# A change to a kernel

A Trainium2 kernel in raw Bass. Each change is traced through the code before it is run; then its result is given, and at the end why.

## The inputs

From the reference program:

~~~python
D_MODEL = 1024
BATCH = 1
SEQ = 256
DEPTH = 1
D_MIX = D_MODEL
LRU_WIDTH = D_MIX // 4
LRU_BLOCKS = 4
LRU_CONV = 4
LRU_C = 8.0
HG_HEADS = 4
HG_DK = 64
HG_DV = 64
HG_CHUNK = 64
ATT_HEADS = 8
ATT_HD = 64
MOBA_BLOCK = 256
MOBA_TOPK = 3
Q_BLOCK = 64
D_FF = 4 * D_MODEL
EPS = 1e-6
NEG = -1e30
TINY = 1e-30
SPLITS = (LRU_WIDTH, LRU_WIDTH,
          HG_HEADS * HG_DK, HG_HEADS * HG_DK, HG_HEADS * HG_DV, HG_HEADS * HG_DV,
          ATT_HEADS * ATT_HD, ATT_HEADS * ATT_HD, ATT_HEADS * ATT_HD)
D_IN = sum(SPLITS)
D_OUT_CAT = LRU_WIDTH + HG_HEADS * HG_DV + ATT_HEADS * ATT_HD
GLA_HEADS = 4
GLA_DK = 128
GLA_DV = 256
GLA_RANK = 16
GLA_TAU = 16.0
GLA_CHUNK = 64
GLA_QK = GLA_HEADS * GLA_DK
GLA_V = GLA_HEADS * GLA_DV
SGU_GROUPS = 8
SGU_CH = D_MODEL // SGU_GROUPS
SGU_W = SGU_GROUPS * SGU_CH
SGU_CHUNK = 128
PEER_HEADS = 8
PEER_NKEYS = 128
PEER_NEXP = PEER_NKEYS * PEER_NKEYS
PEER_DQ = 256
PEER_TOPK = 16
PEER_BLOCK = 128
IN_WIDTH = sum(IN_SIZES)
def setup_inputs(seed=0):
    out = dict(first_inputs(seed))
    for name, value in second_inputs(seed + 1).items():
        if name != "x":
            out[name + "_2"] = value
    return out
def setup_inputs(seed=0):
    import zlib
    import numpy as np
    out = dict(_drawn_inputs(seed))
    spreads = {}
    factors = {'lru_ba': 8.0,
     'lru_bx': 8.0,
     'hg_norm_w': 4.724,
     'lru_out_norm': 2.936,
     'b_ada_2': 4.011,
     'norm1_w_2': 8.0,
     'b_alpha_2': 8.0,
     'gla_norm_w_2': 8.0,
     'sgu_ln_w_2': 8.0,
     'sgu_ln_b_2': 8.0,
     'sgu_b_2': 8.0,
     'norm2_w_2': 8.0,
     'peer_w_q_2': 8.0,
     'peer_keys1_2': 8.0,
     'peer_keys2_2': 8.0,
     'peer_down_2': 8.0,
     'peer_up_2': 8.0,
     'final_norm_w_2': 2.818}
    for name, (base, spread) in spreads.items():
        noise = np.random.default_rng([zlib.crc32(name.encode()), seed]).standard_normal(out[name].shape)
        drawn = base * np.exp(spread * noise) if base else spread * noise
        out[name] = __import__('jax').numpy.asarray(drawn.astype(out[name].dtype))
    for name, factor in factors.items():
        out[name] = (out[name] * factor).astype(out[name].dtype)
    return out
~~~

## The kernel

This version passes the check below. Parts that the changes do not touch are left out, as marked.

~~~python
import concourse.bass as bass
from concourse import mybir
from concourse.alu_op_type import AluOpType as ALU
from contextlib import ExitStack
import numpy as np
F32 = mybir.dt.float32
F32R = mybir.dt.float32r
U32 = mybir.dt.uint32
BF16 = mybir.dt.bfloat16
ACT = mybir.ActivationFunctionType
AX = mybir.AxisListType
P = 128
D = 1024
T = 256
TT = T // P
KC = D // P
EPS = 1e-6
TINY = 1e-30
NEXP_ROWS = 128
R = 4
N_IN_F, N_IN_M, N_WOUT, N_FFN, N_IN2_F, N_IN2_M, N_WOUT2, N_WQ, N_PEER = 8, 8, 8, 32, 8, 48, 8, 16, NEXP_ROWS
T_IN_F = 0
T_IN_M = T_IN_F + N_IN_F
T_IN_QK = T_IN_M + N_IN_M
T_WOUT = T_IN_QK + N_IN_F
T_FFN = T_WOUT + N_WOUT
T_IN2_F = T_FFN + 2 * N_FFN
T_IN2_M = T_IN2_F + N_IN2_F
T_WOUT2 = T_IN2_M + N_IN2_M
# ... lines 30 to 36 left out
ADA_IN_FFN = 12
GROUPS = ["mix_T", "in_M", "y_T", "wout", "mlp_T", "ffn", "in2_T", "m_sv", "m_su", "m_v", "m_r",
# ... lines 39 to 42 left out
def acc_freed(group, bank):
    before = GROUPS[:GROUPS.index(group)]
    if not before or group == "peer":
        return None
    if group == "in_M":
        return (("turned_lo", turn("mix", 4, 1)), ("gy_done", 1), ("ri_done", 1), ("ld_done", 1))[bank]
    if group == "wout":
# ... lines 50 to 60 stand in the diff
def acc_filled(group, bank):
    before = GROUPS[:GROUPS.index(group)]
    return sum(4 if g in TRANSPOSES else 3 for g in before) + bank + 1
# ... lines 64 to 83 stand in the diff
def scaled_at(name, n):
    return 2 * SCALED.index(name) + n
def squared(name, n=2):
    return 2 * SQUARES.index(name) + n
def rooted(name):
    return ROOTS.index(name) + 1
# ... lines 90 to 96 left out
    def sync(self):
        self.eng.wait_ge(self.sem, self.n)
def build(nc, x, stream, ada, cols, rows, lru_w, hgmask, causal, alibi, iota, walr, wup, sguw, keys, out):
    ctx = ExitStack()
    with ctx:
        def sb(name, shape, dt=F32):
            return ctx.enter_context(nc.sbuf_tensor(name, shape, dt))
        sems = {}
        def S(name):
            if name not in sems:
                sems[name] = ctx.enter_context(nc.semaphore(name))
            return sems[name]
# ... lines 109 to 116 stand in the diff
        xs = sb("xs", [P, TT * D])
        ident = sb("ident", [P, P])
        col = sb("col", [P, NCOLS])
        st = sb("st", [P, 64])
        mod = sb("mod", [P, 32])
        arena = sb("arena", [P, 32768])
        xres = xs[:, :].rearrange("p (a d) -> p a d", a=TT)
# ... lines 124 to 131 left out
        def take(n, *dims):
            a = arena[:, top[0]:top[0] + n]
            top[0] += n
            assert top[0] <= 32768, top[0]
            if len(dims) == 2:
                a = a.rearrange("p (a b) -> p a b", a=dims[0])
            if len(dims) == 3:
                a = a.rearrange("p (a b c) -> p a b c", a=dims[0], b=dims[1])
            return a
        xn = take(2048, TT, D)
        xg = take(2048, KC, T)
        tmp = take(1024)
        ones = take(128)
        neghalf, sil, one = st[:, 48:56], st[:, 56:64], st[:, 46:47]
        gate1 = take(1024)
# ... lines 147 to 154 left out
        tiny = take(16)
# ... lines 156 to 159 left out
        att = take(1024, 8, P)
# ... lines 161 to 171 left out
        qk = take(2048, 8, T)
# ... lines 173 to 175 left out
        def ada_sum(g):
            if g in (0, 1, 8, 9):
                return gate2[:, (g % 2) * 512:(g % 2 + 1) * 512]
            if g >= 10:
                return tmp[:, (g % 2) * 512:(g % 2 + 1) * 512]
            return ada_late[:, (g - 2) * 512:(g - 1) * 512]
        hkf, hqf, h1f, h2f = (t_.rearrange("p a b -> p (a b)") for t_ in (hk, hq, h1, h2))
        AT = take(1536, 12, P)
        go = take(2048, TT, D)
# ... lines 185 to 188 left out
        wal = take(128, KC, 16)
        wupt = t1.rearrange("p a b -> p (a b)")[0:16, 0:512]
# ... lines 191 to 196 stand in the diff
        ky = take(256, 2, P)
        scs = take(4096, 32, P)
# ... lines 199 to 210 left out
        tiu = take(256, 16, 16)
        t1f = take(256, 16, 16)
# ... lines 213 to 224 stand in the diff
        def tot_copy(h):
            return h1f if h == 1 else h2f[:, TOT_AT[h]:TOT_AT[h] + 512 // h]
        def c_(name, j=None, n=1):
            a, b = COLS[name]
            return col[:, a:b] if j is None else col[:, a + j:a + j + n]
        def s_(k, n=2):
            return st[:, 2 * k:2 * k + n]
        in2_sq = st[:, 40:44]
        SS = dict(mix=0, lru=1, att=2, mlp=3, fin=4, n1=5, sgm=6, sgv=7, n2=8, last=9, sgs=10)
        RS_AT = 12
        raw_full = [S(f"raw_full{s}") for s in range(R)]
        ada_full = [S(f"ada_full{s}") for s in range(R)]
        hi_done, lo_done, tile_used = S("hi_done"), S("lo_done"), S("tile_used")
        acc_ready = S("acc_ready")
# ... lines 239 to 241 left out
        def _(sp):
            def tile(slot, row, free):
                if free is not None:
                    sp.wait_ge(lo_done, free)
                sp.dma_start(raw[:, slot, :], stream[bass.ds(row, P), :]).then_inc(raw_full[slot], 16)
# ... lines 247 to 279 left out
            first = ADA_IN_FFN + R + 26
            with sp.Fori(0, 6) as i:
                for u in range(R):
                    for n in (first + 2 * u, first + 2 * u + 1):
# ... lines 284 to 293 stand in the diff
                .then_inc(S("consts2_in"), 16)
# ... lines 295 to 303 stand in the diff
            for n in range(T_WOUT2 + 4, T_WOUT2 + 8):
                tile(n % R, n * P, n - R + 1)
            for n in range(ADA_FIRST + R, ADA_FIRST + R + 2):
                ada_tile(n)
            for n in range(T_WQ, T_WQ + 8):
# ... lines 309 to 311 left out
                if n == T_WQ + 2:
                    sp.wait_ge(S("ada_rows"), 2)
                    sp.dma_start(gate2, rows[:, 6 * D:7 * D].to_broadcast([P, D])).then_inc(S("gate2_b"), 16)
            sp.wait_ge(S("unturned"), scaled_at("wq", 2))
# ... lines 316 to 338 left out
        def _(pool):
# ... lines 340 to 343 left out
            def los(a, b):
                with pool.Fori(0, (b - a) // R) as i:
                    for u in range(R):
                        lo((a + u) % R, i * R + (a + u + 1))
                for n in range(b - (b - a) % R, b):
                    lo(n % R, n + 1)
            own = Steps(pool, S("pool_steps"))
            def rs(name, tt=None):
                a = 2 * (RS_AT + SS[name])
                return st[:, a:a + 2] if tt is None else st[:, a + tt:a + tt + 1]
            def root(sem, count, total, dst, scale):
                pool.wait_ge(sem, count)
                own(nc.gpsimd.tensor_scalar(dst, total, scale, EPS, ALU.mult, ALU.add))
                own.sync()
                nc.gpsimd.tensor_tensor(dst, dst, neghalf[:, 0:dst.shape[-1]], ALU.pow).then_inc(S("roots"), 1)
# ... lines 359 to 368 left out
            root(S("hg_ss"), 1, hss, hrs, 1.0 / 64)
            lo(T_WOUT % R, T_WOUT + 1)
# ... lines 371 to 382 stand in the diff
            los(T_IN2_M + 40 + R - 1, T_WQ + 1)
            root(S("squares"), squared("wq", 1), s_(SS["n2"])[:, 0:1], rs("n2", 0), 1.0 / D)
            lo((T_WQ + 1) % R, T_WQ + 2)
            root(S("squares"), squared("wq", 2), s_(SS["n2"])[:, 1:2], rs("n2", 1), 1.0 / D)
            pool.wait_ge(S("unturned"), scaled_at("wq", 2))
# ... lines 388 to 396 left out
                nc.gpsimd.tensor_tensor(dst, dst, neghalf[:, 0:1], ALU.pow).then_inc(S("roots"), 1)
        @block.scalar
        def _(act):
            def hi(slot, group, used):
                act.wait_ge(raw_full[slot], group * 16 + 16)
                if used is not None:
                    act.wait_ge(tile_used, used)
                nc.scalar.activation(whi[:, slot, :], raw[:, slot, :], ACT.Copy).then_inc(hi_done, 1)
            def his(a, b):
                with act.Fori(0, (b - a) // R) as i:
                    for u in range(R):
                        hi((a + u) % R, i + (a + u) // R, i * R + (a + u + 1 - R))
                upper_of(b - (b - a) % R, b)
            def upper_of(a, b):
                for n in range(a, b):
                    hi(n % R, n // R, n + 1 - R)
            own = Steps(act, S("act_steps"))
            def rs(name, tt):
                a = 2 * (RS_AT + SS[name]) + tt
                return st[:, a:a + 1]
            def sums(src, tt, n, scratch, dst, done):
                nc.scalar.activation(scratch[:, tt, 0:n], src, ACT.Square, accum_out=dst[:, tt:tt + 1])\
                    .then_inc(done, 1)
            def halves(b):
                return [(2 * b + j, bank[b][:, j * T:(j + 1) * T]) for j in range(2)]
            def upper(group, gains=None, first=0, banks=range(4)):
                for b in banks:
                    act.wait_ge(acc_ready, acc_filled(group, b))
                    if gains is None:
                        last = nc.scalar.activation(xh[:, 2 * b:2 * b + 2, :],
                                                    bank[first + b][:, :].rearrange("p (a t) -> p a t", a=2), ACT.Copy)
# ... lines 428 to 433 stand in the diff
                    act.wait_ge(acc_ready, acc_filled(group, 2 * pair + 1))
                    for k, src in halves(2 * pair + 1):
                        own(nc.scalar.activation(src, src, ACT.Identity, scale=gains[:, k:k + 1], bias=shifts[:, k:k + 1]))
                    act.wait_ge(S("affine"), n_affine + pair + 1)
                    own.sync()
                    for b in (2 * pair, 2 * pair + 1):
                        nc.scalar.activation(xh[:, 2 * b:2 * b + 2, :],
                                             bank[b][:, :].rearrange("p (a t) -> p a t", a=2), ACT.Copy)\
                            .then_inc(S("turned_hi"), 1)
# ... lines 443 to 566 left out
            def unit(slot, used, n):
# ... lines 568 to 572 left out
                nc.scalar.activation(w_, u_, ACT.Square).then_inc(S("ffn_act"), 1)
            def units(base, count):
# ... lines 575 to 582 left out
                with act.Fori(0, (count - 2) // 2) as j:
                    for u in range(2):
                        unit(u, j * 4 + (base + 4 + 2 * u), j * 2 + (3 + u))
                        his_of(j, 2 + u)
# ... lines 587 to 602 stand in the diff
                        act.wait_ge(acc_ready, acc_filled(group, b))
                    else:
                        act.wait_ge(tile_used, tiles_end)
                    extra = {} if sum_to is None else dict(accum_out=sum_to[:, b:b + 1])
# ... lines 607 to 615 stand in the diff
                nc.scalar.activation(xn[:, tt, :], msv[:, tt, :], ACT.Square, bias=s_(SS["sgm"])[:, tt:tt + 1],
                                     accum_out=s_(SS["sgv"])[:, tt:tt + 1]).then_inc(S("squares"), 1)
# ... lines 618 to 622 left out
            nc.scalar.activation(t1, t1, ACT.Ln, bias=1.0).then_inc(S("z_ln"), 1)
# ... lines 624 to 626 left out
            nc.scalar.activation(t3, t1, ACT.Exp, scale=-1.0 / 16).then_inc(S("g_dec"), 1)
# ... lines 628 to 658 left out
            act.wait_ge(S("roots"), rooted("wq0"))
            act.wait_ge(S("squares"), squared("wq", 1))
            nc.scalar.activation(xn[:, 0, :], xres[:, 0, :], ACT.Copy, scale=rs("n2", 0)).then_inc(S("unturned"), 1)
            act.wait_ge(S("x3_done"), 4)
# ... lines 663 to 669 stand in the diff
                k = i * R if i is not None else 0
                act.wait_ge(tile_used, k + (T_PEER + c + 1))
# ... lines 672 to 707 left out
            act.wait_ge(S("weighted"), 2 + N_PEER)
# ... lines 709 to 713 left out
            for b in range(4):
                act.wait_ge(S("x4_done"), b + 1)
                at = (b // 2, slice((b % 2) * 512, (b % 2 + 1) * 512))
                nc.scalar.activation(last_sq[:, at[0], at[1]], xres[:, at[0], at[1]], ACT.Square,
# ... lines 718 to 724 stand in the diff
                        pe.wait_ge(S("turned_lo"), turn(turned, 4, k // 2 + 1))
                    h_, l_ = whi[:, slot, k * P:(k + 1) * P], wlo[:, slot, k * P:(k + 1) * P]
# ... lines 727 to 732 stand in the diff
                pe.wait_ge(lo_done, count)
                start = start or group is not None
                for b in banks:
                    tt, half = b // 2, b % 2
# ... lines 737 to 744 left out
                    if used and b == banks[-1]:
                        last.then_inc(tile_used, 1)
                    elif final:
                        last.then_inc(acc_ready, 1)
            def m_group(a, group, turned=None, before=lambda k: None, within={}):
                for k in range(KC):
# ... lines 751 to 753 left out
                    def part(**kw):
                        m_tile((a + k) % R, a + k + 1, xh[:, k, :], xl[:, k, :], group if k == 0 else None,
                               final=(k == KC - 1), **kw)
# ... lines 757 to 762 left out
            def m_group_by_halves(a, group, twice, turned=None, before_last=lambda: None):
                def tile(k, **kw):
                    m_tile((a + k) % R, a + k + 1, xh[:, k, :], xl[:, k, :], final=(k == KC - 1), **kw)
                for k in range(KC):
                    if turned and k % 2 == 0:
                        pe.wait_ge(S("turned_lo"), turn(turned, 4, k // 2 + 1))
                    if k < KC - twice:
                        tile(k, group=group if k == 0 else None)
                    else:
                        tile(k, banks=(0, 1), used=False)
                for k in range(KC - twice, KC):
# ... lines 774 to 779 stand in the diff
                        pe.wait_ge(S(f"x_in{tt}"), 16)
                    elif name == "mlp":
                        pe.wait_ge(S("x1_done"), 2 * tt + 2)
                    else:
                        pe.wait_ge(S("unturned"), scaled_at(name, tt + 1))
# ... lines 785 to 841 left out
                f_tile(n % R, n + 1, bank[4 + n % 2][:, 0:T], None if n else "mix")
# ... lines 843 to 846 left out
            m_group(T_IN_M, "in_M",
                    before=lambda k: level_scores(k - 1) if k else None, within={KC - 1: lambda: level_scores(7)})
            def ada_columns(g):
                pe.wait_ge(ada_used, 4 * (g + 1))
                for j in range(4):
                    last = nc.tensor.matmul(bank[7][:, 4 * g + j:4 * g + j + 1], ada_sum(g)[:, j * P:(j + 1) * P], one,
                                            start=True, stop=True)
# ... lines 854 to 860 stand in the diff
                pe.wait_ge(S("in_f"), N_IN_F + 4 * (h // 2 // 2) + 2 * (h // 2 % 2) + 2)
                if h and h < 6:
# ... lines 863 to 963 left out
            for g in range(2):
# ... lines 965 to 1004 stand in the diff
                                        alT, start=True, stop=True)
# ... lines 1006 to 1047 left out
                f_tile((T_WQ + n) % R, T_WQ + n + 1, bank[4 + n][:, 0:T], None if n else "wq")
# ... lines 1049 to 1099 left out
            def expert_m(c, i, **kw):
                k = i * R if i is not None else 0
                pe.wait_ge(S("u_lo"), k + (c + 1))
                m_tile(c % R, k + (T_UP + c + 1), xh[:, c % R, :], xl[:, c % R, :], **kw)
# ... lines 1104 to 1106 left out
            with pe.Fori(0, HALF // R - 1) as i:
                for u in range(R):
                    weights4(HALF + R + u, i)
                    expert_m(R + u, i)
# ... lines 1111 to 1119 stand in the diff
            tst, tsc, ttt, stt = nc.vector.tensor_tensor, nc.vector.tensor_scalar, nc.vector.tensor_tensor, \
                nc.vector.scalar_tensor_tensor
            def rs(name, tt):
                a = 2 * (RS_AT + SS[name]) + tt
                return st[:, a:a + 1]
            def turned(name, gains, first=0):
                for b in range(4):
                    v.wait_ge(S("turned_hi"), turn(name, 4, b + 1))
# ... lines 1128 to 1130 left out
                    else:
                        for j in range(2):
                            k = 2 * b + j
# ... lines 1134 to 1139 stand in the diff
                    for j in range(2):
                        k = 2 * b + j
                        src = bank[b][:, j * T:(j + 1) * T]
                        last = tsc(src, src, gains[:, k:k + 1], shifts[:, k:k + 1], ALU.mult, ALU.add)
                    last.then_inc(S("affine"), 1)
                turned(name, None)
            def ada_tile(n):
# ... lines 1147 to 1152 left out
                if g in (8, 9) and m == 3:
                    v.wait_ge(S("ada_cols"), g - 7)
                for j in range(2):
                    k = 2 * m + j
                    src = w_[:, j * 512:(j + 1) * 512]
# ... lines 1158 to 1165 left out
                        own.sync()
            def gate_row(g, gate, rows_in):
# ... lines 1168 to 1174 stand in the diff
                else:
                    v.wait_ge(tile_used, tiles_end)
            v.wait_ge(S("col_in"), 16)
            stt(tiny[:, 0:2], c_("lam"), -1.0, c_("lam"), ALU.mult, ALU.max).then_inc(S("lam_abs"), 1)
# ... lines 1179 to 1183 left out
            ttt(sil, sil, c_("c"), ALU.mult).then_inc(S("sil_done"), 1)
            v.wait_ge(S("sil_done"), 1)
            def in_f(n):
                v.wait_ge(tile_used, n + 1 if n < N_IN_F else T_IN_QK + n - N_IN_F + 1)
                k = F_ORDER[n]
                d_, src = zF[:, k, :], bank[4 + n % 2][:, 0:T]
# ... lines 1190 to 1399 left out
            def x_half(b):
                return xres[:, b // 2, (b % 2) * 512:(b % 2 + 1) * 512]
            for b in range(4):
                filled("wout", b, T_FFN)
                ttt(x_half(b), x_half(b), bank[b][:, :], ALU.add).then_inc(S("x1_done"), 1)
            turned("mlp", c_("mlp"))
            v.wait_ge(S("squares"), squared("mlp"))
# ... lines 1407 to 1409 left out
            for i in range(N_FFN):
                v.wait_ge(S("ffn_act"), i + 1)
                if i >= 2:
                    v.wait_ge(tile_used, T_FFN + 2 * i - 1)
                ttt(ul[:, i % 2, :], bank[4 + i % 2][:, T:2 * T], uh[:, i % 2, :].bitcast(F32), ALU.subtract)\
# ... lines 1415 to 1466 stand in the diff
                for b in range(4):
                    filled(group, b, tiles_end)
                    nc.vector.tensor_copy(dst[:, b // 2, (b % 2) * 512:(b % 2 + 1) * 512], bank[b][:, :])\
                        .then_inc(S(done), 1)
# ... lines 1471 to 1474 left out
            stt(t1, t2, -1.0, t2, ALU.mult, ALU.max).then_inc(S("z_abs"), 1)
# ... lines 1476 to 1478 left out
            tsc(s_(SS["sgm"]), s_(SS["sgm"]), -1.0 / D, None, ALU.mult).then_inc(S("sg_mean"), 1)
# ... lines 1480 to 1637 left out
                nc.vector.tensor_copy(picks[:, j, :], bank[6][:, j * T:(j + 1) * T]).then_inc(S("weighted"), 1)
# ... lines 1639 to 1711 left out
def columns(v_):
    return v_.reshape(-1, P).T
# ... lines 1714 to 1718 left out
def kernel(**inputs):
# ... lines 1720 to 1723 left out
    at = np.cumsum([0, 512, 512, 1024, 1024, 16, 1024, 1024, 1024, 1024])
    q2, k2, v2, r2, alr, su, sv, ga, gb = (w_in2[:, at[j]:at[j + 1]] for j in range(9))
# ... lines 1726 to 1738 left out
    hg = a["hg_norm_w"][0]
    b_ada = a["b_ada_2"][0].reshape(6, D)
    w_ada = a["w_ada_2"][0].reshape(4, 2, P, 6, 2, 512)[:, :, :, [0, 1, 3, 4, 2, 5]]
    w_ada = w_ada.transpose(3, 4, 0, 2, 1, 5).reshape(N_ADA * P, D)
    cols = np.concatenate([
# ... lines 1744 to 1750 stand in the diff
                           a["final_norm_w_2"], b_ada[2], b_ada[5]])[None]
    lru = [a[n][0].reshape(2, 2, 64, 64).transpose(1, 2, 0, 3).reshape(P, 128) for n in ("lru_wa", "lru_wx")]
# ... lines 1753 to 1782 left out
~~~

## The check

Each version is built for the chip and then run in the instruction-level simulator with its race detector on. The run must end, and the outputs must be finite and agree with the reference within bounds. A version can fail by a data race, a semaphore race, a deadlock, NaN or inf, wrong values, a read of memory that it has not written, or a refusal by the build. The simulator fills memory that was never written with NaN and refuses most reads of bytes that still belong to an earlier tile. The race detector takes semaphore waits and drains, with what follows from them, as order. Queue order serves between TensorE's matmuls and transposes, except in the row-tile case below; on another engine it does not order a compute instruction's write after an earlier compute instruction's read, whatever the distance. It also counts as data races, when nothing orders them, two engines on one PSUM bank and 32-partition quadrant, reads included; two matmuls from different row tiles of one tiling mode into one bank and quadrant; and two Pool instructions in which different Q7 cores both read or both write the same 16 partitions, the cores being counted from each operand's start partition. A wait on an engine's compute instruction covers its earlier compute instructions. Most reads of SBUF or PSUM bytes last written under another tensor's name are refused, padding included.

## Change 1, to the kernel above

~~~diff
--- before.py
+++ after.py
@@ -50,11 +50,11 @@
         return (("turned_lo", turn("y", 4, 1)), ("turned_lo", turn("y", 4, 2)), ("a_raw", 6), ("a_pT", 6))[bank]
     last = before[-1]
     if last == "in2_T":
-        return "xg_out", bank + 1
+        return "qk_out", (7, 6, 6, 8)[bank]
     if group == "merged_T":
         return "go_done", 1
     if group == "in2_T":
-        return "unturned", scaled_at("in2", bank // 2 + 1)
+        return "ffn_lo", N_FFN
     if last == "merged_T":
         return "unturned", scaled_at("merged", bank // 2 + 1)
     return ("turned_lo", turn(last[:-2], 4, bank + 1)) if last in TRANSPOSES else (READ_OUT[last], bank + 1)
@@ -64,20 +64,26 @@
 COLS = {}
 _at = 0
 for _name, _n in [("mix", 8), ("mlp", 8), ("n1", 8), ("n2", 8), ("ygain", 8), ("bada", 32), ("c", 8),
-                  ("convw", 8), ("convb", 2), ("ba", 2), ("bx", 2), ("lam", 2), ("balpha", 4), ("sgb", 8)]:
+                  ("convw", 8), ("wfin", 8), ("convb", 2), ("ba", 2), ("bx", 2), ("lam", 2), ("balpha", 4), ("sgb", 8)]:
     COLS[_name] = (_at, _at + _n)
     _at += _n
 NCOLS = _at
+ROW_BANK = {8: 3, 9: 3, 10: 6, 11: 7}
+IN2_BANK = [0, 1, 2, 0, 1, 2, 0, 3]
+SHIFTS = dict(in2=1)
 LEVELS = [1, 2, 4, 8, 16, 32, 64]
 TOT_AT = {2: 0, 4: 256, 8: 384, 16: 448, 32: 480, 64: 496}
 F_ORDER = [0, 1, 2, 3, 6, 7, 4, 5, 8, 12, 9, 13, 10, 14, 11, 15]
 Y_BANKS = [0, 1, 4, 5]
+T_BANKS = dict(in2_T=[4, 5, 6, 7], merged_T=[4, 5, 6, 7], wq_T=[4, 5, 7, 0])
+def turn_bank(group, b):
+    return T_BANKS[group][b]
 PAIRS = [(a, b) for a in range(16) for b in range(16) if (a + 1) * (b + 1) <= 16]
 NPAIR = len(PAIRS)
-TURNS = ["mix", "y", "mlp", "in2", "merged", "wq"]
-SCALED = ["in2", "merged", "wq"]
+TURNS = ["mix", "y", "mlp", "in2", "in2n", "merged", "wq"]
+SCALED = ["merged", "wq"]
 SQUARES = ["mix", "lru", "att", "mlp", "fin", "sgv", "wq"]
-ROOTS = ["mix", "hg", "lru", "att", "fin0", "in20", "fin1", "in21", "sgv", "gla", "wq0", "wq1",
+ROOTS = ["mix", "hg", "lru", "att", "in2", "fin", "sgv", "gla", "wq0", "wq1",
          "last0", "last1"]
 def turn(name, per, n):
     return per * TURNS.index(name) + n
@@ -109,8 +115,9 @@
         raw = sb("raw", [P, R, 1024])
         whi = sb("whi", [P, R, 1024], F32R)
         wlo = sb("wlo", [P, R, 1024], F32R)
-        xh = sb("xh", [P, KC, T], F32R)
-        xl = sb("xl", [P, KC, T], F32R)
+        xhs = sb("xhs", [P, KC, T + 2], F32R)
+        xls = sb("xls", [P, KC, T + 2], F32R)
+        xh, xl = xhs[:, :, 0:T], xls[:, :, 0:T]
         ua = sb("ua", [P, 2, T])
         uh = sb("uh", [P, 2, T], F32R)
         ul = sb("ul", [P, 2, T], F32R)
@@ -191,6 +198,7 @@
         alT = t1.rearrange("p a b -> p (a b)")[0:16, 512:768]
         gss, grs = take(8), take(8)
         gain = take(16)
+        gain_fin = take(8)
         top[0] = shared
         pq = take(4096, 16, T)
         top[0] = 16384
@@ -213,12 +221,14 @@
         t2f = take(256, 16, 16)
         tg = take(256, 16, 16)
         tsm, trs = take(16), take(16)
+        in2_r = go[:, 0, 0:T]
         units3 = arena[:, :].rearrange("p (n t) -> p n t", t=T)
         fin_t = arena[:, 2048:4096].rearrange("p (a d) -> p a d", a=TT)
         fin_g = arena[:, 4096:5120]
         fin_w = arena[:, 5120:6144]
         fin_o = arena[:, 6144:8192].rearrange("p (a d) -> p a d", a=TT)
         last_sq = arena[:, 8192:10240].rearrange("p (a d) -> p a d", a=TT)
+        wshifts = tiny[:, 14:16]
         bank = [ctx.enter_context(nc.psum_tensor(f"bank{i}", [P, 512], F32)) for i in range(8)]
         def tot(h):
             return bank[7][:, :] if h == 1 else bank[6][:, TOT_AT[h]:TOT_AT[h] + 512 // h]
@@ -284,10 +294,9 @@
                         tile(n % R, i * (2 * R * P) + n * P, i * (2 * R) + (n - R + 1))
                     n = ADA_IN_FFN + R + u
                     ada_tile(n, i * (R * P) + n * P, i * R + (n - R + 1))
-            for n in range(first + 48, T_IN2_F + 8):
+            for n in range(first + 48, T_IN2_F + 12):
                 tile(n % R, n * P, n - R + 1)
             sp.wait_ge(S("fin_done"), 2)
-            sp.wait_ge(S("ada_cols"), 8)
             sp.dma_start(wal.rearrange("p a b -> p (a b)"), walr).then_inc(S("consts2_in"), 16)
             sp.dma_start(wupt, wup).then_inc(S("consts2_in"), 16)
             sp.dma_start(rw.rearrange("p a b -> p (a b)"), rows[:, 2 * D:4 * D].to_broadcast([P, 2 * D]))\
@@ -295,9 +304,9 @@
             sp.dma_start(sgw.rearrange("p a b -> p (a b)"), sguw).then_inc(S("consts2_in"), 16)
             sp.dma_start(gla_w, rows[:, D:2 * D].to_broadcast([P, D])).then_inc(S("consts2_in"), 16)
             sp.dma_start(caus, causal).then_inc(S("consts2_in"), 16)
-            with sp.Fori(0, (T_WOUT2 + 4 - T_IN2_F - 8) // R) as i:
+            with sp.Fori(0, (T_WOUT2 + 4 - T_IN2_F - 12) // R) as i:
                 for u in range(R):
-                    tile(u, i * (R * P) + (T_IN2_F + 8 + u) * P, i * R + (T_IN2_F + 8 - R + u + 1))
+                    tile(u, i * (R * P) + (T_IN2_F + 12 + u) * P, i * R + (T_IN2_F + 12 - R + u + 1))
             sp.wait_ge(S("go_done"), 1)
             for n in range(ADA_FIRST, ADA_FIRST + R):
                 ada_tile(n)
@@ -371,12 +380,11 @@
             root(S("squares"), squared("lru"), s_(SS["lru"]), rs("lru"), 1.0 / 256)
             los(T_WOUT + 1, T_WOUT + R + 2)
             root(S("squares"), squared("att"), s_(SS["att"]), rs("att"), 1.0 / 512)
-            los(T_WOUT + R + 2, T_IN2_F + R - 1)
-            for tt in range(TT):
-                root(S("squares"), squared("fin", tt + 1), s_(SS["fin"])[:, tt:tt + 1], rs("fin", tt), 1.0 / D)
-                root(S("fin_sq"), tt + 1, rs("n1", tt), rs("n1", tt), 1.0 / D)
-            pool.wait_ge(S("unturned"), scaled_at("in2", 2))
-            los(T_IN2_F + R - 1, T_IN2_M + 8 + R - 1)
+            los(T_WOUT + R + 2, T_IN2_F + R + 1)
+            pool.wait_ge(S("both_sq"), 1)
+            nc.gpsimd.tensor_tensor(rs("n1"), rs("n1"), neghalf[:, 0:2], ALU.pow).then_inc(S("roots"), 1)
+            root(S("squares"), squared("fin"), s_(SS["fin"]), rs("fin"), 1.0 / D)
+            los(T_IN2_F + R + 1, T_IN2_M + 8 + R - 1)
             root(S("squares"), squared("sgv"), s_(SS["sgv"]), rs("sgv"), 1.0 / D)
             los(T_IN2_M + 8 + R - 1, T_IN2_M + 40 + R - 1)
             root(S("gla_ss"), 8, gss, grs, 1.0 / 256)
@@ -428,6 +436,28 @@
                     else:
                         for k, src in halves(b):
                             last = nc.scalar.activation(xh[:, k, :], src, ACT.Copy, scale=gains[:, k:k + 1])
+                    last.then_inc(S("turned_hi"), 1)
+            def shifted(n, group, shifts):
+                for b in range(4):
+                    act.wait_ge(S("rowed"), n + b + 1)
+                    for j in range(2):
+                        src = bank[turn_bank(group, b)][:, j * T:(j + 1) * T]
+                        own(nc.scalar.activation(src, src, ACT.Identity, bias=shifts[:, 2 * b + j:2 * b + j + 1]))
+            def upper_normed(group, bs):
+                own.sync()
+                for b in bs:
+                    nc.scalar.activation(xh[:, 2 * b:2 * b + 2, :],
+                                         bank[turn_bank(group, b)][:, :].rearrange("p (a t) -> p a t", a=2), ACT.Copy)\
+                        .then_inc(S("turned_hi"), 1)
+            def upper_raw(group, gains, shifts):
+                nc.scalar.activation(xhs[:, :, T:T + 2], shifts.unsqueeze(2).to_broadcast([P, KC, 2]), ACT.Copy)\
+                    .then_inc(S("shift_hi"), 1)
+                for b in range(4):
+                    act.wait_ge(acc_ready, acc_filled(group, b))
+                    for j in range(2):
+                        k = 2 * b + j
+                        last = nc.scalar.activation(xh[:, k, :], bank[turn_bank(group, b)][:, j * T:(j + 1) * T], ACT.Copy,
+                                                    scale=gains[:, k:k + 1])
                     last.then_inc(S("turned_hi"), 1)
             def upper_shifted(group, gains, shifts, n_affine):
                 for pair in range(2):
@@ -587,16 +617,17 @@
             units(T_FFN, N_FFN)
             over_xg = xg.rearrange("p a b -> p (a b)").rearrange("p (a d) -> p a d", a=TT)
             over_z = zF.rearrange("p a b -> p (a b)")
+            upper_of(T_IN2_F + R - 1, T_IN2_F + R)
+            act.wait_ge(S("gain_set"), 1)
+            upper_raw("in2_T", gain_fin, mod[:, 0:8])
             for tt in range(TT):
                 act.wait_ge(S("x2_done"), 2 * tt + 2)
                 sums(xres[:, tt, :], tt, D, over_xg, s_(SS["fin"]), S("squares"))
-                for b in (2 * tt, 2 * tt + 1):
-                    act.wait_ge(S("x2_weighted"), b + 1)
-                    nc.scalar.activation(over_z[:, b * 512:(b + 1) * 512], bank[b][:, :], ACT.Square,
-                                         accum_out=in2_sq[:, b:b + 1]).then_inc(S("in2_sq"), 1)
-            upper_of(T_IN2_F + R - 1, T_IN2_F + R)
-            act.wait_ge(S("gain_set"), 1)
-            upper_shifted("in2_T", gain[:, 0:8], mod[:, 0:8], 0)
+            upper_of(T_IN2_F + R, T_IN2_F + R + 1)
+            for b in range(4):
+                act.wait_ge(S("x2_weighted"), b + 1)
+                nc.scalar.activation(over_z[:, b * 512:(b + 1) * 512], xn[:, b // 2, (b % 2) * 512:(b % 2 + 1) * 512],
+                                     ACT.Square, accum_out=in2_sq[:, b:b + 1]).then_inc(S("in2_sq"), 1)
             def read_out(group, tiles_end, dst, func, sum_to=None):
                 for b in range(4):
                     if b < 3:
@@ -607,9 +638,14 @@
                     last = nc.scalar.activation(dst[:, b // 2, (b % 2) * 512:(b % 2 + 1) * 512], bank[b][:, :],
                                                 func, **extra)
                     last.then_inc(S(READ_OUT[group]), 1)
-            for n in range(T_IN2_F + R, T_IN2_F + R + 3):
-                hi(n % R, n // R, n + 1 - R)
-            his(T_IN2_F + R + 3, T_IN2_M + 8 + 3)
+            upper_of(T_IN2_F + R + 1, T_IN2_M + 1)
+            shifted(0, "in2_T", mod[:, 0:8])
+            upper_of(T_IN2_M + 1, T_IN2_M + R - 1)
+            act.wait_ge(S("in2_half"), 1)
+            upper_normed("in2_T", (0, 1))
+            act.wait_ge(tile_used, T_IN2_M)
+            upper_normed("in2_T", (2, 3))
+            his(T_IN2_M + R - 1, T_IN2_M + 8 + 3)
             read_out("m_sv", T_IN2_M + 8, msv, ACT.Gelu, st[:, 2 * SS["sgs"]:2 * SS["sgs"] + 4])
             act.wait_ge(S("sg_mean"), 1)
             for tt in range(TT):
@@ -663,7 +699,7 @@
             sums(xres[:, 1, :], 1, D, xn, s_(SS["n2"]), S("squares"))
             upper_of(T_WQ + 2, T_WQ + R)
             act.wait_ge(S("gain_set"), 2)
-            upper_shifted("wq_T", gain[:, 8:16], mod[:, 16:24], 2)
+            upper_shifted("wq_T", gain[:, 8:16], mod[:, 16:24], 0)
             his(T_WQ + R, T_PEER + R)
             act.wait_ge(S("spilled"), 32)
             def expert_units(c, i):
@@ -718,7 +754,7 @@
                                      accum_out=in2_sq[:, b:b + 1]).then_inc(S("last_sq"), 1)
         @block.tensor
         def _(pe):
-            def f_tile(slot, count, dst, turned=None):
+            def f_tile(slot, count, dst, turned=None, xh=xh, xl=xl, half=None):
                 pe.wait_ge(lo_done, count)
                 for k in range(KC):
                     if turned and k % 2 == 0:
@@ -727,6 +763,8 @@
                     nc.tensor.matmul(dst, h_, xh[:, k, :], start=(k == 0), stop=False)
                     nc.tensor.matmul(dst, h_, xl[:, k, :], start=False, stop=False)
                     last = nc.tensor.matmul(dst, l_, xh[:, k, :], start=False, stop=(k == KC - 1))
+                    if half and k == KC // 2 - 1:
+                        last.then_inc(S(half), 1)
                 last.then_inc(tile_used, 1)
             def m_tile(slot, count, ah, al, group=None, start=False, final=False, banks=range(4),
                        used=True):
@@ -774,6 +812,24 @@
                     if k == KC - 1:
                         before_last()
                     tile(k, banks=(2, 3))
+            def turn_of(group, src, ready, tt, bs):
+                for b in bs:
+                    pe.wait_ge(S(ready), 2 * tt + b // 2 + 1)
+                    if tt == 0:
+                        name, n = acc_freed(group, b)
+                        pe.wait_ge(S(name), n)
+                    for j in range(2):
+                        k = 2 * b + j
+                        last = nc.tensor.transpose(bank[turn_bank(group, b)][:, j * T + tt * P:j * T + (tt + 1) * P],
+                                                   src[:, tt, k * P:(k + 1) * P], ident[:, :])
+                    if tt:
+                        last.then_inc(acc_ready, 1)
+            def root_row(key, dst, done):
+                for tt in range(TT):
+                    at = 2 * (RS_AT + SS[key]) + tt
+                    last = nc.tensor.transpose(dst[:, tt * P:(tt + 1) * P], st[:, at:at + 1].to_broadcast([P, P]),
+                                               ident[:, :])
+                last.then_inc(S(done), 1)
             def transposes(group, name, src, first=0, tts=range(TT)):
                 for tt in tts:
                     if name == "mix":
@@ -854,7 +910,7 @@
                 last.then_inc(S("ada_cols"), 1)
             def ada_row(g):
                 pe.wait_ge(ada_used, 4 * (g - g % 2 + 2))
-                nc.tensor.matmul(bank[6 + g % 2][:, :], one.to_broadcast([P, P]), ada_sum(g), start=True, stop=True)\
+                nc.tensor.matmul(bank[ROW_BANK[g]][:, :], one.to_broadcast([P, P]), ada_sum(g), start=True, stop=True)\
                     .then_inc(S("ada_rows"), 1)
             def a_scores(h):
                 ps = slice(64 * (h % 2), 64 * (h % 2) + 64)
@@ -965,40 +1021,61 @@
                 ada_columns(g)
             ada_columns(2)
             transposes("mlp_T", "mlp", xres)
-            def pairs(base, count, group, name, name_of_turn):
+            LATE = 12
+            def pairs(base, count, group, name, name_of_turn, late):
                 def m_of(slot, count_, u, ready, **kw):
                     pe.wait_ge(S(name + "_lo"), ready)
                     m_tile(slot, count_, uh[:, u, :], ul[:, u, :], **kw)
                 f_tile(base % R, base + 1, bank[4][:, 0:T], name_of_turn)
                 f_tile((base + 1) % R, base + 2, bank[5][:, 0:T])
                 m_of((base + 2) % R, base + 3, 0, 1, group=group)
-                with pe.Fori(0, (count - 2) // 2) as j:
-                    for u in range(2):
-                        pe.wait_ge(S(name + "_lo"), j * 2 + (1 + u))
-                        f_tile((base + 3 + 2 * u) % R, j * 4 + (base + 4 + 2 * u), bank[4 + u][:, 0:T])
-                        m_of((base + 4 + 2 * u) % R, j * 4 + (base + 5 + 2 * u), (1 + u) % 2, j * 2 + (2 + u))
+                for first, end in ((0, LATE), (LATE, (count - 2) // 2)):
+                    with pe.Fori(first, end) as j:
+                        for u in range(2):
+                            pe.wait_ge(S(name + "_lo"), j * 2 + (1 + u))
+                            f_tile((base + 3 + 2 * u) % R, j * 4 + (base + 4 + 2 * u), bank[4 + u][:, 0:T])
+                            m_of((base + 4 + 2 * u) % R, j * 4 + (base + 5 + 2 * u), (1 + u) % 2, j * 2 + (2 + u))
+                    if end == LATE:
+                        late()
                 n = base + 2 * count - 1
                 m_of(n % R, n + 1, (count - 1) % 2, count, final=True)
-            pairs(T_FFN, N_FFN, "ffn", "ffn", "mlp")
-            for g in range(3, 8):
-                ada_columns(g)
+            def late_columns():
+                for g in range(3, 8):
+                    ada_columns(g)
+            pairs(T_FFN, N_FFN, "ffn", "ffn", "mlp", late_columns)
+            pe.wait_ge(S("mod_done"), 1)
+            turn_of("in2_T", xres, "x2_done", 0, (0, 1))
+            turn_of("in2_T", xres, "x2_done", 1, (0, 1))
+            turn_of("in2_T", xres, "x2_done", 0, (2, 3))
+            turn_of("in2_T", xres, "x2_done", 1, (2, 3))
+            def qk2_tile(n, turned=None, half=None):
+                pe.wait_ge(S("x2_done" if n < 3 else "qk_out"), n + 1 if n < 3 else n - 2)
+                f_tile((T_IN2_F + n) % R, T_IN2_F + n + 1, bank[IN2_BANK[n]][:, 0:T + 2], turned, xhs, xls, half)
+            for n in range(3):
+                qk2_tile(n, None if n else "in2")
+            pe.wait_ge(S("roots"), rooted("in2"))
+            pe.wait_ge(S("x2_done"), 4)
+            root_row("n1", bank[3], "in2_row")
+            qk2_tile(3)
+            pe.wait_ge(S("in2_row_out"), 1)
             ada_row(8)
-            transposes("in2_T", "in2", xn)
-            pe.wait_ge(S("mod_done"), 1)
+            qk2_tile(4)
+            qk2_tile(5)
+            pe.wait_ge(S("gate1_done"), 1)
             ada_row(9)
-            for n in range(2):
-                f_tile((T_IN2_F + n) % R, T_IN2_F + n + 1, bank[4 + n][:, 0:T], None if n else "in2")
-            for n in range(2, N_IN2_F):
-                pe.wait_ge(S("qk_out"), n - 1)
-                f_tile((T_IN2_F + n) % R, T_IN2_F + n + 1, bank[4 + n % 2][:, 0:T])
+            qk2_tile(6)
             pe.wait_ge(S("gate1_done"), 2)
-            pe.wait_ge(S("xg_out"), 4)
-            pe.wait_ge(S("consts2_in"), 96)
-            for k in range(KC):
-                last = nc.tensor.matmul(bank[6][0:16, 0:T], wal[:, k, :], xg[:, k, :], start=(k == 0),
-                                        stop=(k == KC - 1))
-            last.then_inc(S("alr"), 1)
-            m_group(T_IN2_M, "m_sv")
+            qk2_tile(7, half="in2_half")
+            def decays(k):
+                if k != KC - 2:
+                    return
+                pe.wait_ge(S("xg_out"), 4)
+                pe.wait_ge(S("consts2_in"), 96)
+                for k in range(KC):
+                    last = nc.tensor.matmul(bank[6][0:16, 0:T], wal[:, k, :], xg[:, k, :], start=(k == 0),
+                                            stop=(k == KC - 1))
+                last.then_inc(S("alr"), 1)
+            m_group(T_IN2_M, "m_sv", "in2n", before=decays)
             pe.wait_ge(S("alr_out"), 1)
             for h in range(4):
                 last = nc.tensor.matmul(bank[6 + h // 2][:, (h % 2) * T:(h % 2 + 1) * T], wupt[:, h * P:(h + 1) * P],
@@ -1111,9 +1188,9 @@
             with pe.Fori(0, HALF // R - 1) as i:
                 for u in range(R):
                     expert_m(HALF + u, i)
-            for b in range(4):
+            for banks in ((0, 1), (2, 3)):
                 for c in range(N_PEER - R, N_PEER):
-                    expert_m(c, None, final=(c == N_PEER - 1), banks=(b,), used=b == 3)
+                    expert_m(c, None, final=(c == N_PEER - 1), banks=banks, used=banks == (2, 3))
         @block.vector
         def _(v):
             own = Steps(v, S("dve_steps"))
@@ -1134,6 +1211,39 @@
                             last = stt(xl[:, k, :], bank[b][:, j * T:(j + 1) * T], gains[:, k:k + 1],
                                        xh[:, k, :].bitcast(F32), ALU.mult, ALU.subtract)
                     last.then_inc(S("turned_lo"), 1)
+            def shift_lower(n, shifts):
+                v.wait_ge(S("shift_hi"), n)
+                ttt(xls[:, :, T:T + 2], shifts.unsqueeze(2).to_broadcast([P, KC, 2]), xhs[:, :, T:T + 2].bitcast(F32),
+                    ALU.subtract)
+            def turned_raw(name, gains, bs=range(4)):
+                for b in bs:
+                    v.wait_ge(S("turned_hi"), turn(name, 4, b + 1))
+                    for j in range(2):
+                        k = 2 * b + j
+                        last = stt(xl[:, k, :], bank[turn_bank(name + "_T", b)][:, j * T:(j + 1) * T], gains[:, k:k + 1],
+                                   xh[:, k, :].bitcast(F32), ALU.mult, ALU.subtract)
+                    last.then_inc(S("turned_lo"), 1)
+            def rowed(group, gains, row, b):
+                for j in range(2):
+                    k = 2 * b + j
+                    src = bank[turn_bank(group, b)][:, j * T:(j + 1) * T]
+                    last = stt(src, src, gains[:, k:k + 1], row, ALU.mult, ALU.mult)
+                last.then_inc(S("rowed"), 1)
+            def turned_normed(group, name):
+                for b in range(4):
+                    v.wait_ge(S("turned_hi"), turn(name, 4, b + 1))
+                    ttt(xl[:, 2 * b:2 * b + 2, :], bank[turn_bank(group, b)][:, :].rearrange("p (a t) -> p a t", a=2),
+                        xh[:, 2 * b:2 * b + 2, :].bitcast(F32), ALU.subtract).then_inc(S("turned_lo"), 1)
+            def normed(n, d_, src, row, scale, done):
+                if n >= 2:
+                    v.wait_ge(S(done), n - 1)
+                wshift = wshifts[:, n % 2:n % 2 + 1]
+                own(nc.vector.tensor_copy(wshift, src[:, T:T + 1]))
+                own(ttt(d_, src[:, 0:T], row, ALU.mult)); own.sync()
+                if scale is None:
+                    tsc(d_, d_, wshift, None, ALU.add).then_inc(S(done), 1)
+                else:
+                    tsc(d_, d_, wshift, scale, ALU.add, ALU.mult).then_inc(S(done), 1)
             def turned_shifted(group, name, gains, shifts):
                 for b in (0, 2):
                     v.wait_ge(acc_ready, acc_filled(group, b))
@@ -1168,7 +1278,7 @@
                 v.wait_ge(S("ada_rows"), g - 7)
                 v.wait_ge(S(rows_in), 16)
                 dst = gate[:, (g % 2) * 512:(g % 2 + 1) * 512]
-                return ttt(dst, bank[6 + g % 2][:, :], dst, ALU.add)
+                return ttt(dst, bank[ROW_BANK[g]][:, :], dst, ALU.add)
             def filled(group, b, tiles_end):
                 if b < 3:
                     v.wait_ge(acc_ready, acc_filled(group, b))
@@ -1415,52 +1525,56 @@
                     .then_inc(S("ffn_lo"), 1)
                 if 2 <= i < 2 + ADA_FIRST - ADA_IN_FFN:
                     ada_tile(ADA_IN_FFN + i - 2)
+                if i == N_FFN - 2:
+                    v.wait_ge(S("ada_cols"), 8)
+                    ttt(mod[:, :], bank[7][:, 0:32], c_("bada"), ALU.add).then_inc(S("mod_done"), 1)
+                    v.wait_ge(S("mod_done"), 1)
+                    own(stt(gain[:, 0:8], mod[:, 8:16], 1.0, c_("n1"), ALU.add, ALU.mult)); own.sync()
+                    ttt(gain_fin, gain[:, 0:8], c_("wfin"), ALU.mult).then_inc(S("gain_set"), 1)
+                    stt(gain[:, 8:16], mod[:, 24:32], 1.0, c_("n2"), ALU.add, ALU.mult).then_inc(S("gain_set"), 1)
+            for b in range(4):
+                filled("ffn", b, T_IN2_F)
+                stt(x_half(b), bank[b][:, :], rs("mlp", b // 2), x_half(b), ALU.mult, ALU.add).then_inc(S("x2_done"), 1)
+            def weighted(b):
+                v.wait_ge(S("x2_done"), b + 1)
+                ttt(xn[:, b // 2, (b % 2) * 512:(b % 2 + 1) * 512], x_half(b), tmp[:, (b % 2) * 512:(b % 2 + 1) * 512],
+                    ALU.mult).then_inc(S("x2_weighted"), 1)
             v.wait_ge(S("consts1_in"), 64)
-            v.wait_ge(S("ffn_lo"), N_FFN)
-            for half in range(2):
-                own(nc.vector.tensor_copy(bank[4 + half][:, :], tmp[:, half * 512:(half + 1) * 512]))
-            own.sync()
-            for tt in range(TT):
-                for b in (2 * tt, 2 * tt + 1):
-                    filled("ffn", b, T_IN2_F)
-                    stt(x_half(b), bank[b][:, :], rs("mlp", tt), x_half(b), ALU.mult, ALU.add).then_inc(S("x2_done"), 1)
-                v.wait_ge(S("x2_done"), 2 * tt + 2)
-                for b in (2 * tt, 2 * tt + 1):
-                    ttt(bank[b][:, :], x_half(b), bank[4 + b % 2][:, :], ALU.mult).then_inc(S("x2_weighted"), 1)
-            for tt in range(TT):
-                r1, r2 = rs("fin", tt), rs("n1", tt)
-                v.wait_ge(S("in2_sq"), 2 * tt + 2)
-                own(ttt(r2, in2_sq[:, 2 * tt:2 * tt + 1], in2_sq[:, 2 * tt + 1:2 * tt + 2], ALU.add)); own.sync()
-                v.wait_ge(S("roots"), rooted(f"fin{tt}"))
-                tsc(r2, r2, r1, r1, ALU.mult, ALU.mult).then_inc(S("fin_sq"), 1)
-            v.wait_ge(S("ada_cols"), 8)
-            ttt(mod[:, :], bank[7][:, 0:32], c_("bada"), ALU.add).then_inc(S("mod_done"), 1)
-            v.wait_ge(S("mod_done"), 1)
-            stt(gain[:, 0:8], mod[:, 8:16], 1.0, c_("n1"), ALU.add, ALU.mult).then_inc(S("gain_set"), 1)
-            for tt in range(TT):
-                v.wait_ge(S("roots"), rooted(f"in2{tt}"))
-                for b in (2 * tt, 2 * tt + 1):
-                    last = tsc(xn[:, tt, (b % 2) * 512:(b % 2 + 1) * 512], bank[b][:, :], rs("n1", tt), rs("fin", tt),
-                               ALU.mult, ALU.mult)
-                last.then_inc(S("unturned"), 1)
-            v.wait_ge(S("gain_set"), 1)
-            turned_shifted("in2_T", "in2", gain[:, 0:8], mod[:, 0:8])
-            for tt in range(TT):
-                stt(xres[:, tt, :], xres[:, tt, :], rs("fin", tt), tmp, ALU.mult, ALU.mult).then_inc(S("fin_done"), 1)
-            def in2_f(n):
+            shift_lower(SHIFTS["in2"], mod[:, 0:8])
+            weighted(0)
+            turned_raw("in2", gain_fin, (0, 1))
+            weighted(1)
+            turned_raw("in2", gain_fin, (2, 3))
+            weighted(2)
+            weighted(3)
+            both, ones_sq = s_(SS["sgm"]), s_(SS["sgv"])
+            v.wait_ge(S("squares"), squared("fin"))
+            own(tsc(ones_sq, s_(SS["fin"]), EPS / D, EPS * EPS, ALU.mult, ALU.add))
+            v.wait_ge(S("in2_sq"), 4)
+            parts = in2_sq.rearrange("p (a b) -> p a b", a=2)
+            own(ttt(both.unsqueeze(2), parts[:, :, 0:1], parts[:, :, 1:2], ALU.add)); own.sync()
+            r2 = st[:, 2 * (RS_AT + SS["n1"]):2 * (RS_AT + SS["n1"]) + 2]
+            stt(r2, both, 1.0 / D, ones_sq, ALU.mult, ALU.add).then_inc(S("both_sq"), 1)
+            v.wait_ge(S("in2_row"), 1)
+            nc.vector.tensor_copy(in2_r, bank[3][:, 0:T]).then_inc(S("in2_row_out"), 1)
+            v.wait_ge(S("in2_row_out"), 1)
+            for n in range(N_IN2_F):
                 v.wait_ge(tile_used, T_IN2_F + n + 1)
-                tsc(qk[:, n, :], bank[4 + n % 2][:, 0:T], 128 ** -0.5 if n < 4 else 1.0, None, ALU.mult)\
-                    .then_inc(S("qk_out"), 1)
-            for n in range(2):
-                in2_f(n)
+                normed(n, qk[:, n, :], bank[IN2_BANK[n]], in2_r, 128 ** -0.5 if n < 4 else None, "qk_out")
+                if 2 <= n < 6:
+                    rowed("in2_T", gain_fin, in2_r, n - 2)
+                if n == 5:
+                    v.wait_ge(S("roots"), rooted("fin"))
+                    for tt in range(TT):
+                        stt(xres[:, tt, :], xres[:, tt, :], rs("fin", tt), tmp, ALU.mult, ALU.mult)\
+                            .then_inc(S("fin_done"), 1)
+                if n in (4, 6):
+                    gate_row(8 + (n - 4) // 2, gate1, "gate1_b").then_inc(S("gate1_done"), 1)
+            turned_normed("in2_T", "in2n")
             for b in range(4):
-                nc.vector.tensor_copy(xg[:, 2 * b:2 * b + 2, :], bank[b][:, :].rearrange("p (a t) -> p a t", a=2))\
+                nc.vector.tensor_copy(xg[:, 2 * b:2 * b + 2, :],
+                                      bank[turn_bank("in2_T", b)][:, :].rearrange("p (a t) -> p a t", a=2))\
                     .then_inc(S("xg_out"), 1)
-            for g in (8, 9):
-                gate_row(g, gate1, "gate1_b").then_inc(S("gate1_done"), 1)
-            stt(gain[:, 8:16], mod[:, 24:32], 1.0, c_("n2"), ALU.add, ALU.mult).then_inc(S("gain_set"), 1)
-            for n in range(2, N_IN2_F):
-                in2_f(n)
             v.wait_ge(S("alr"), 1)
             nc.vector.tensor_copy(alT, bank[6][0:16, 0:T]).then_inc(S("alr_out"), 1)
             def read_out(group, tiles_end, dst, done):
@@ -1744,7 +1858,7 @@
         columns(a["norm_mix"][0]), columns(a["norm_mlp"][0]), columns(a["norm1_w_2"][0]), columns(a["norm2_w_2"][0]),
         columns(np.concatenate([a["lru_out_norm"][0], hg, hg, hg, hg, a["att_out_norm"][0]])),
         columns(b_ada[[0, 1, 3, 4]].reshape(-1)), columns(a["c_2"][0]),
-        a["lru_conv_w"][0].reshape(4, 2, P).transpose(2, 1, 0).reshape(P, 8), columns(a["lru_conv_b"][0]),
+        a["lru_conv_w"][0].reshape(4, 2, P).transpose(2, 1, 0).reshape(P, 8), columns(a["norm_final"]), columns(a["lru_conv_b"][0]),
         columns(a["lru_ba"][0]), columns(a["lru_bx"][0]), columns(a["lru_lambda"][0]), columns(a["b_alpha_2"][0]),
         a["sgu_b_2"][0].T], 1)
     rows = np.concatenate([a["norm_final"], a["gla_norm_w_2"][0], a["sgu_ln_w_2"][0], a["sgu_ln_b_2"][0],
~~~

### Trace

1. The diff, hunk by hunk.
- `acc_freed`: m_sv's banks are freed by `qk_out` (7,6,6,8); in2_T's by `ffn_lo`.
- Tables: a `wfin` column, `ROW_BANK`, `IN2_BANK`, `T_BANKS`, turn "in2n"; `SCALED` and `ROOTS` are shortened.
- Buffers: `xhs`/`xls` of T+2 columns with `xh`/`xl` as views; `gain_fin`, `in2_r` in `go`, `wshifts` in `tiny[14:16]`.
- SP: tiles through T_IN2_F+11 come before the constants; the `ada_cols` wait is removed.
- Pool: one power for rs n1, then the fin root.
- ACT: `upper_raw`, `shifted`, `upper_normed`; squares are read from `xn`.
- PE: `turn_of`, `root_row`, late `ada_columns`, `qk2_tile`, `decays`, expert tail by bank pairs.
- DVE: mod and gain at i=30, `weighted`, `turned_raw`, `rowed`, `normed`, `turned_normed`.
- Host: `norm_final` columns after the conv weights.

2. Space. Printed tensors per partition: arena 131072, xs 8192, raw/whi/wlo 49152, xhs+xls 2·8·258·4=16512, ua/uh/ul 6144, ident 512, col 116·4=464, st 256, mod 128. The sum is 212432 against about 208 KiB. It fits, with growth of 160 bytes. Lines 124 to 131 are left out and could hold more; no overflow is printed. `gain_fin` adds 8 arena columns, guarded by the assert.

3. Is `wfin` in the same place on both sides? COLS has it after convw and before convb; the host puts `columns(a["norm_final"])` there. Equal.

4. FFN with late columns. T_FFN=32, T_IN2_F=96, T_IN2_M=104. The two loops cover j=0..11 and 12..14, so 15 trips as before. After j=11 PE has issued f units 0..25 and used tiles through 82. `ada_columns(7)` needs `ada_used` 32, hence ada tile 31, which DVE does at i=21, from units already issued. SP loads it in trip i=3, behind raw tile 73, which needs `lo_done` 70. All of that lies behind PE's position, so no cycle forms. At i=30 DVE waits `ada_cols` 8 and reads bank 7.

5. Gains. `gain` is synced before `gain_fin`; ACT's `gain_set` ≥ 1 also covers `mod`. DVE's `turned_raw` reads `gain_fin` after `turned_hi`, which follows ACT's wait. `gain` is now set before ACT writes `over_z` and `over_xg`. Do these overlap? The arena layout lines are left out, so that cannot be settled here.

6. Transposes. `turn_of` waits `x2_done` 2·tt+b//2+1, which matches column half b//2. Banks 4..7: `ffn_lo` 32 frees 4 and 5, `mod_done` frees bank 7. acc_ready rises only on tt=1, in order b=0,1,2,3, four in all, as `acc_filled` counts.

7. Raw turning. ACT writes the shift columns, then xh behind acc_ready, which PE signals after its FFN reads. `shift_lower` precedes the `turned_lo` increments, so PE's reads of columns T and T+1 are covered. Output is 258 fp32 columns, 1032 bytes; the Trainium skill limits a matmul output to one 2 KiB bank.

8. Statistics. `ones_sq` = EPS·sum/D + EPS², and r2 = both/D + `ones_sq`. With r1 the first root, r1·rsqrt(r1²m+EPS) = (m+EPS(ms+EPS))^-0.5, which is what the power gives. Pool waits `both_sq`, then powers (root "in2"), then "fin"; ROOTS has that order. `in2_sq` 4 comes after hi(100), which needs only tile_used 97 (qk tile 0), whose lo is done before Pool blocks: lo runs through tile 100 first.

9. qk tiles. Tiles 0,1,2 take banks 0,1,2 after `x2_done` n+1. The row goes to bank 3 after `x2_done` 4; DVE copies it, and `in2_row_out` frees bank 3 for ada_row(8). Tile 3 uses bank 0 after `qk_out` 1, tile 4 bank 1 after 2, tile 5 bank 2 after 3. DVE at n=4 adds gate row 8 (`gate1_done` 1), then PE writes ada_row(9) to bank 3. Tile 6 uses bank 0 after `qk_out` 4; DVE at n=6 gives `gate1_done` 2; tile 7 uses bank 3. m_sv bank 0 needs tile 6 (7), bank 1 tile 4 (6 suffices), bank 2 tile 5 (6), bank 3 tile 7 (8). No waits cross.

10. `normed`. wshift n%2 is rewritten after `qk_out` n-1, so after tile n-2's final read. Copy and product are synced before the add; one PSUM operand each. (x·r+shift)·scale is right.

11. `rowed` on banks 4..7 at n=2..5 writes what DVE read in `turned_raw`. Is that write after read ordered? turned_lo → PE → tile_used → DVE's wait closes it. ACT's `shifted` follows `rowed` b+1, one bank behind DVE. hi(104) waits tile_used 101 and hi(106) waits 103, neither depending on ACT's later work.

12. `upper_normed` (0,1) rewrites xh chunks 0..3 after `in2_half`, placed on k=3's last matmul of tile 7; chunks 4..7 are still being read, and they are disjoint. (2,3) waits tile_used 104. DVE writes xl after n=7's tile_used 104. m_sv waits "in2n" turns.

13. `decays` at k=6 writes bank 6 after `xg_out` 4, so all DVE reads are over, and ACT's reads precede turned_hi. SP: tile 107 needs lo_done 104, which needs hi(103), tile_used 100; then `fin_done` 2 from n=5 releases the constants. `ada_cols` 8 follows from `fin_done`, so the removed wait is still implied.

14. xres rewritten at n=5: PE transposes precede tile_used, ACT's squares are waited, DVE's `weighted` reads return through `in2_sq` 4. ACT's later write of xn follows its own reads through in2_sq, DVE and `sg_mean`. Both hold.

15. in2_r lies in `go`. Its write follows roots, hence in2_sq, so ACT scratch cannot land on it later. Whether rw, sgw or another constant shares those bytes is in omitted lines; go's take is separate from wal's.

16. Expert tail: pairs (0,1) and (2,3) still give three acc_ready and one tile_used per c, on bank 3. `upper_shifted` for wq starts affine at 0, since in2 no longer increments it; `unturned` drops in2 on both sides.

17. Weighing: no fault found in printed lines. The riskiest new access is ACT's rewrite of xh chunks 0..3 under tile 7, closed by `act.wait_ge(S("in2_half"), 1)`. The remaining doubt is arena aliasing of `in2_r` and the earlier-set `gain`. The forecast is a pass.

Verdict before the run: it passes the check (chance of passing: 73 in 100).

### Result

The version passed the check. It also gave the right result on a Trainium2 chip.

## Why change 1 passed

A near version deadlocked:

~~~text
DeadlockException: Deadlock detected!
simulate(): machine quiescent with 18 timeline(s) still parked — deadlock:
  core 0 I-1180: parked on SemWait { wait: SyncWait { sync_type: semaphore, id: 100, ant_name: Some("raw_full0"), wait_mode: sem_ge_imm, wait_value: Some(432), wait_reg: None }, receive_overhead_ns: 4 }
  core 0 I-333: parked on SemWait { wait: SyncWait { sync_type: semaphore, id: 119, ant_name: Some("fin_done"), wait_mode: sem_ge_imm, wait_value: Some(2), wait_reg: None }, receive_overhead_ns: 0 }
[cut]
~~~

From that version to this one:

~~~diff
--- before.py
+++ after.py
@@ -295,8 +295,7 @@
                     n = ADA_IN_FFN + R + u
                     ada_tile(n, i * (R * P) + n * P, i * R + (n - R + 1))
-            for n in range(first + 48, T_IN2_F + 8):
+            for n in range(first + 48, T_IN2_F + 12):
                 tile(n % R, n * P, n - R + 1)
             sp.wait_ge(S("fin_done"), 2)
-            sp.wait_ge(S("ada_cols"), 8)
             sp.dma_start(wal.rearrange("p a b -> p (a b)"), walr).then_inc(S("consts2_in"), 16)
             sp.dma_start(wupt, wup).then_inc(S("consts2_in"), 16)
@@ -306,7 +305,7 @@
             sp.dma_start(gla_w, rows[:, D:2 * D].to_broadcast([P, D])).then_inc(S("consts2_in"), 16)
             sp.dma_start(caus, causal).then_inc(S("consts2_in"), 16)
-            with sp.Fori(0, (T_WOUT2 + 4 - T_IN2_F - 8) // R) as i:
+            with sp.Fori(0, (T_WOUT2 + 4 - T_IN2_F - 12) // R) as i:
                 for u in range(R):
-                    tile(u, i * (R * P) + (T_IN2_F + 8 + u) * P, i * R + (T_IN2_F + 8 - R + u + 1))
+                    tile(u, i * (R * P) + (T_IN2_F + 12 + u) * P, i * R + (T_IN2_F + 12 - R + u + 1))
             sp.wait_ge(S("go_done"), 1)
             for n in range(ADA_FIRST, ADA_FIRST + R):
@@ -701,5 +700,5 @@
             upper_of(T_WQ + 2, T_WQ + R)
             act.wait_ge(S("gain_set"), 2)
-            upper_shifted("wq_T", gain[:, 8:16], mod[:, 16:24], 2)
+            upper_shifted("wq_T", gain[:, 8:16], mod[:, 16:24], 0)
             his(T_WQ + R, T_PEER + R)
             act.wait_ge(S("spilled"), 32)
@@ -1565,4 +1564,9 @@
                 if 2 <= n < 6:
                     rowed("in2_T", gain_fin, in2_r, n - 2)
+                if n == 5:
+                    v.wait_ge(S("roots"), rooted("fin"))
+                    for tt in range(TT):
+                        stt(xres[:, tt, :], xres[:, tt, :], rs("fin", tt), tmp, ALU.mult, ALU.mult)\
+                            .then_inc(S("fin_done"), 1)
                 if n in (4, 6):
                     gate_row(8 + (n - 4) // 2, gate1, "gate1_b").then_inc(S("gate1_done"), 1)
@@ -1572,7 +1576,4 @@
                                       bank[turn_bank("in2_T", b)][:, :].rearrange("p (a t) -> p a t", a=2))\
                     .then_inc(S("xg_out"), 1)
-            v.wait_ge(S("roots"), rooted("fin"))
-            for tt in range(TT):
-                stt(xres[:, tt, :], xres[:, tt, :], rs("fin", tt), tmp, ALU.mult, ALU.mult).then_inc(S("fin_done"), 1)
             v.wait_ge(S("alr"), 1)
             nc.vector.tensor_copy(alT, bank[6][0:16, 0:T]).then_inc(S("alr_out"), 1)
~~~

It holds because SP reaches its `fin_done` wait only after loading the raw tiles ACT needs first, and DVE reaches `fin_done` before it needs ACT's normalised halves.

The near version closed a cycle. Its `raw_full0` wait of 432 = 27·16 is most likely ACT's `hi` for tile 104 (group 26). SP had loaded only through tile 103, and then stood at `fin_done` ≥ 2, the second printed wait. `fin_done` followed `turned_normed` and the `xg` copies, which need the in2n `turned_hi` from `upper_normed`. ACT issues that only after `upper_of(T_IN2_F + R + 1, T_IN2_M + 1)`, which includes tile 104.

Now `range(first + 48, T_IN2_F + 12)` loads through 107, while ACT needs through 106 before `upper_normed`. DVE also increments `fin_done` at `n == 5`, without in2n. By the code either move breaks this cycle; each alone is not run.

A second stop stood behind it: `upper_shifted("wq_T", ..., 2)` waits `affine` ≥ 3, but only wq's two increments remain. The 0 repairs that (not run separately).

The deciding rule, from code and message, is that an in-order stream parked on a semaphore cannot issue the increment another stream awaits.

The trace in hindsight. The forecast was right. Step 13 decided it: it follows SP to tile 107 and has `fin_done` 2 come from n=5, the two facts the near version lacked. Step 16 closes the `affine` count that would have stopped ACT later. Step 17 names `in2_half` as the riskiest access; the near version's run broke instead at the load and `fin_done` order. Steps 2, 5 and 15 rested on left-out lines; the result settles those doubts for this build and run, including the space, `gain` and `in2_r` aliasing, and the chip result was also right.

To carry over. When a consumer stream is reordered so that it needs later weight tiles before some result, check that the loader issues those tiles before any wait that depends on that result. When a user of a shared counter is removed, recount the later waits' offsets.
